# A change to a kernel

A Trainium2 kernel in Tile for eight cores. Each change is traced through the code before it is run; then its result is given, and at the end why.

## The inputs

From the reference program:

~~~python
D_MODEL = 2048
BATCH = 1
SEQ = 512
DEPTH = 1
CHUNK = 64
HEAD_DIM = 64
EPS = 1e-5
A_Q_HEADS = 16
A_KV_HEADS = 4
A_GROUP = A_Q_HEADS // A_KV_HEADS
A_WINDOW = 128
A_PREV_CHUNKS = A_WINDOW // CHUNK - 1
A_WIDTH = A_Q_HEADS * HEAD_DIM
A_KV_WIDTH = A_KV_HEADS * HEAD_DIM
B_HEADS = 16
B_PREV_CHUNKS = 8
B_REL_CLIP = 256
B_WIDTH = B_HEADS * HEAD_DIM
IN_WIDTH = A_WIDTH + 2 * A_KV_WIDTH + 3 * B_WIDTH
D_FF = 4 * D_MODEL
NEG_INF = -1e30
kernel_name = "gated_chunk_hybrid_swa_relbias_encoder"
_drawn_inputs = setup_float32
def setup_float32(seed: int = 0) -> dict:
    key = jax.random.key(0)
    ks = jax.random.split(key, 16)
    f32 = jnp.float32
    def w(k, shape, fan_in):
        return jax.random.normal(k, shape, f32) * (fan_in ** -0.5)
    return {
        "x": jax.random.normal(ks[0], (BATCH, SEQ, D_MODEL), f32),
        "norm_mix_g": 1.0 + 0.05 * jax.random.normal(ks[1], (DEPTH, D_MODEL), f32),
        "w_in": w(ks[2], (DEPTH, D_MODEL, IN_WIDTH), D_MODEL),
        "a_sinks": 0.5 * jax.random.normal(ks[3], (DEPTH, A_KV_HEADS, A_GROUP), f32),
        "b_rel_bias": 0.1 * jax.random.normal(ks[4], (DEPTH, B_HEADS, 2 * B_REL_CLIP + 1), f32),
        "w_branch_a": w(ks[5], (DEPTH, A_WIDTH, D_MODEL), A_WIDTH),
        "w_branch_b": w(ks[6], (DEPTH, B_WIDTH, D_MODEL), B_WIDTH),
        "w_gate": w(ks[7], (DEPTH, D_MODEL, 2 * D_MODEL), D_MODEL),
        "w_out": w(ks[8], (DEPTH, D_MODEL, D_MODEL), D_MODEL),
        "norm_mlp_g": 1.0 + 0.05 * jax.random.normal(ks[9], (DEPTH, D_MODEL), f32),
        "w_mlp_in": w(ks[10], (DEPTH, D_MODEL, D_FF), D_MODEL),
        "w_mlp_out": w(ks[11], (DEPTH, D_FF, D_MODEL), D_FF),
        "norm_final_g": 1.0 + 0.05 * jax.random.normal(ks[12], (D_MODEL,), f32),
    }
def setup_float32(seed=0):
    import zlib
    import numpy as np
    out = dict(_drawn_inputs(seed))
    spreads = {}
    factors = {'norm_mix_g': 4.055, 'a_sinks': 52.776, 'b_rel_bias': 8.0, 'norm_mlp_g': 2.921}
    for name, (base, spread) in spreads.items():
        noise = np.random.default_rng([zlib.crc32(name.encode()), seed]).standard_normal(out[name].shape)
        drawn = base * np.exp(spread * noise) if base else spread * noise
        out[name] = __import__('jax').numpy.asarray(drawn.astype(out[name].dtype))
    for name, factor in factors.items():
        out[name] = (out[name] * factor).astype(out[name].dtype)
    return out
def setup_inputs():
    return {k: jnp.asarray(v).astype(jnp.bfloat16) for k, v in setup_float32(0).items()}
~~~

## The kernel

This version passes the check below.

~~~python
import numpy as np
import concourse.bass as bass
import concourse.tile as tile
from concourse import mybir
from concourse.libnrt import PhysicalAddress, get_dma_mask_from_physical, logical_to_physical_core_id
dt = mybir.dt
BF, F32 = dt.bfloat16, dt.float32
AF = mybir.ActivationFunctionType
OP = mybir.AluOpType
AX = mybir.AxisListType
ALL = ("core_a", "core_b", "hbm")
NEG = -1.0e30
EPS = 1e-5
def input_shard_spec():
    return {
        "x": (None, ALL, None),
        "b_rel_bias": (None, ALL, None),
        "w_branch_a": (None, None, ALL),
        "w_branch_b": (None, None, ALL),
        "w_out": (None, None, ALL),
        "norm_mlp_g": (None, ALL),
        "w_mlp_in": (None, None, ALL),
        "w_mlp_out": (None, ALL, None),
    }
def _consts():
    import ml_dtypes
    p = np.arange(128)[:, None]
    q = np.arange(128)[None, :]
    j = np.arange(256)[None, :]
    ident = (p == q).astype(np.float32)
    grp = (p // 8 == q // 8).astype(np.float32)
    dist = np.abs(127 - p - j + 128).astype(np.float32)
    lo = np.where(p >= 64, 64, 128)
    mask = np.where((j >= lo) & (j < lo + 128), 0.0, NEG).astype(np.float32)
    strip = np.zeros((128, 135), np.float32)
    strip[:, 7:135:8] = (p % 16 == np.arange(16)[None, :])
    c = np.concatenate([ident, grp, dist, mask, strip], axis=1)
    slopes = (2.0 ** (-8.0 * np.arange(1, 17) / 16)).astype(np.float32)
    return c.astype(ml_dtypes.bfloat16), -slopes.reshape(1, 16)
def kernel(tc, ins, outs):
    nc = tc.nc
    out = outs[0]
    G = [list(range(8))]
    cnp, snp = _consts()
    c_dram = nc.inline_tensor(cnp, name="kconsts")
    s_dram = nc.inline_tensor(snp, name="kslopes")
    rext_d = nc.dram_tensor("rext_scratch", [2, 640], BF)
    x = ins["x"][0]
    w_in = ins["w_in"][0]
    w_gate = ins["w_gate"][0]
    from contextlib import ExitStack
    with ExitStack() as es:
        wp = es.enter_context(tc.sbuf_pool(name="wp", bufs=1))
        cp = es.enter_context(tc.sbuf_pool(name="cp", bufs=1))
        ap_ = es.enter_context(tc.sbuf_pool(name="actp", bufs=1))
        ps = es.enter_context(tc.psum_pool(name="ps", bufs=1))
        early = ExitStack()
        ep = early.enter_context(tc.sbuf_pool(name="ep", bufs=1))
        PE, SP, POOL = mybir.EngineType.PE, mybir.EngineType.SP, mybir.EngineType.Pool
        ACT, DVE = mybir.EngineType.Activation, mybir.EngineType.DVE
        es.enter_context(tc.manual_schedule(engines={PE, SP, POOL, ACT, DVE}))
        def acc(shape, dtype=F32):
            return ps.tile(shape, dtype, name="bank", tag="bank", bufs=8)
        SYNC = mybir.DependencyInfo(mybir.DependencyClass.Sync, mybir.DependencyReason.DATA)
        paced = []
        def paced_load(dst, src, lag=3):
            d = nc.sync.dma_start(out=dst, in_=src)
            if len(paced) >= lag:
                tc.add_manual_dep(d.ins, paced[-lag].ins.name, SYNC, reason="pace")
            paced.append(d)
        xown = ep.tile([64, 2048], BF, name="xown")
        cst = cp.tile([128, 903], BF, name="cst")
        nc.sync.dma_start(out=xown[:], in_=x[:, :])
        nc.scalar.dma_start(out=cst[:, 0:256], in_=c_dram[:, 0:256])
        pid = nc.sync.partition_id()
        pe_pid = nc.tensor.partition_id()
        ident = cst[:, 0:128]
        grow = cp.tile([18, 128], BF, name="grow")
        nc.gpsimd.dma_start(out=grow[0:16], in_=ins["norm_mix_g"].rearrange("o (k p) -> (o k) p", p=128))
        nc.gpsimd.dma_start(out=grow[16:18], in_=ins["norm_mlp_g"].rearrange("o (k p) -> (o k) p", p=128))
        kvo = (pid // 2) * 64
        col = [(0, kvo + 1024, 64), (64, kvo + 1280, 64), (128, pid * 128, 128), (256, pid * 128 + 2560, 128),
               (384, pid * 128 + 1536, 128), (512, pid * 128 + 3584, 128)]
        wv = w_in.rearrange("(s j p) c -> j p s c", s=4, j=4, p=128)
        win = [ep.tile([128, 4, 640], BF, name=f"win{j}") for j in range(4)]
        tab = ep.tile([2, 513], BF, name="tab")
        win_d = [[] for _ in range(4)]
        def load_win(j, after=None):
            for (d0, s0, n) in col:
                d = nc.sync.dma_start(out=win[j][:, :, d0:d0 + n], in_=wv[j][:, :, bass.ds(s0, n)])
                if after is not None:
                    tc.add_manual_dep(d.ins, after, SYNC, reason="pace")
                win_d[j].append(d.ins.name)
        load_win(0)
        warm = ep.tile([128, 512], BF, name="warm")
        nc.vector.memset(warm[:], 0.0)
        tiny = cp.tile([128, 1], F32, name="tiny")
        nc.vector.memset(tiny[:], 1.0)
        epst = cp.tile([128, 1], F32, name="epst")
        nc.vector.memset(epst[:], EPS)
        ones = ep.tile([128, 128], F32, name="ones")
        nc.vector.memset(ones[:], 1.0)
        nc.scalar.activation(tiny[:], tiny[:], AF.Sqrt)
        wps = acc([128, 512])
        for _ in range(5):
            nc.tensor.matmul(wps[:], lhsT=warm[:, 0:128], rhs=warm[:], start=True, stop=True)
        ss2 = cp.tile([64, 2], F32, name="ss2")
        junk = win[3][0:64].rearrange("p k c -> p (k c)")
        nc.scalar.activation(junk[:, 0:1024], xown[:, 0:1024], AF.Square, accum_out=ss2[:, 0:1])
        nc.vector.tensor_tensor_reduce(out=junk[:, 1024:2048], in0=xown[:, 1024:2048], in1=xown[:, 1024:2048], scale=1.0, scalar=0.0,
                                       op0=OP.mult, op1=OP.add, accum_out=ss2[:, 1:2])
        gps = acc([128, 18], BF)
        nc.tensor.transpose(gps[:], grow[:], ident[0:18, 0:18])
        xrp = acc([128, 16, 64], BF)
        for b in range(16):
            nc.tensor.transpose(xrp[:, b, :], xown[:, 128 * b:128 * b + 128], ident[0:64, 0:64])
        rs = cp.tile([64, 1], F32, name="rs")
        nc.vector.tensor_tensor(rs[:], ss2[:, 0:1], ss2[:, 1:2], op=OP.add)
        nc.scalar.activation(rs[:], rs[:], AF.Sqrt, scale=1.0 / 2048, bias=epst[0:64, 0:1])
        gT = cp.tile([128, 4, 4], F32, name="gT")
        nc.vector.tensor_copy(gT[:], gps[:, 0:16].rearrange("p (s j) -> p j s", j=4))
        xrv = xrp[:].rearrange("p (s j) t -> p j s t", j=4)
        xg = ep.tile([128, 4, 4, 64], F32, name="xg")
        def scale_g(j, a=0, b=4):
            nc.vector.tensor_tensor(xg[:, j, a:b], xrv[:, j, a:b], gT[:, j, a:b].unsqueeze(2).to_broadcast([128, b - a, 64]), op=OP.mult)
        nc.vector.reciprocal(rs[:], rs[:])
        mk = ep.tile([64, 64], F32, name="mk")
        nc.vector.tensor_scalar_mul(mk[:], ident[0:64, 0:64], rs[:, 0:1])
        scale_g(0, 0, 2)
        sps = acc([128, 64])
        nc.tensor.matmul(sps[:], lhsT=ones[0:64, :], rhs=mk[:], start=True, stop=True)
        for _ in range(4):
            nc.tensor.matmul(wps[:], lhsT=warm[:, 0:128], rhs=warm[:], start=True, stop=True)
        rt = ep.tile([128, 64], F32, name="rt")
        xnT = [ap_.tile([128, 8, 4, 64], BF, name=f"xnT{j}", tag="ag", bufs=8) for j in range(1, 4)]
        xn0 = ap_.tile([128, 2, 8, 2, 64], BF, name="xnT0", tag="ag", bufs=8)
        pieces = [(xn0[:, 0], 0, 0, 2), (xn0[:, 1], 0, 2, 4)] + [(xnT[j][:], j + 1, 0, 4) for j in range(3)]
        xrs = ep.tile([128, 16, 64], BF, name="xrs")
        with tc.collective(replica_groups=G, shared_outs=[t for t, _, _, _ in pieces], sems=5) as cc:
            for n, (dst, j, a, b) in enumerate(pieces):
                if n in (1, 2):
                    scale_g(j, a, b)
                o = ep.tile([128, b - a, 64], BF, name=f"xo{n}")
                eng, rr = (nc.vector, sps) if j < 2 else (nc.gpsimd, rt)
                d = eng.tensor_tensor(o[:], xg[:, j, a:b], rr[:].unsqueeze(1).to_broadcast([128, b - a, 64]), op=OP.mult)
                if j >= 2:
                    tc.add_manual_dep(d.ins, win_d[j - 1][3], SYNC, reason="pace")
                if n == 0:
                    gate_i = d.ins.name
                inc = cc.remote_dma_broadcast_einops(dst, o[:], remote_sem=cc.sems[n], repeat="R p k t -> S p R k t")
                cc.wait_inc(cc.sems[n], inc, acquire=[dst])
                if n == 2:
                    nc.scalar.copy(rt[:], sps[:])
                    nc.scalar.copy(xrs[:], xrp[:])
                    nc.scalar.activation(tiny[:], tiny[:], AF.Exp)
                    scale_g(2)
                    scale_g(3)
                    load_win(1, gate_i)
                    nc.sync.dma_start(out=tab[:], in_=ins["b_rel_bias"][0])
                    load_win(2)
        def xnp(j, k, r=slice(0, 8)):
            return xn0[:, k // 2, r, k % 2, :] if j == 0 else xnT[j - 1][:, r, k, :]
        load_win(3)
        nc.sync.dma_start(out=cst[:, 256:903], in_=c_dram[:, 256:903])
        gm = cp.tile([128, 2], F32, name="gm")
        nc.vector.tensor_copy(gm[:], gps[:, 16:18])
        gmh = cp.tile([128, 2], F32, name="gmh")
        nc.vector.tensor_scalar_mul(gmh[:], gm[:], 0.5)
        grpm = cp.tile([128, 128], F32, name="grpm")
        nc.vector.tensor_copy(grpm[:], cst[:, 128:256])
        slope = cp.tile([128, 2], F32, name="slope")
        nc.sync.dma_start(out=slope[:], in_=s_dram[:, bass.ds(pid * 2, 2)].to_broadcast([128, 2]))
        sink_b = cp.tile([128, 2], BF, name="sink_b")
        nc.sync.dma_start(out=sink_b[:], in_=ins["a_sinks"].rearrange("o a b -> o (a b)")[:, bass.ds(pid * 2, 2)].to_broadcast([128, 2]))
        wg = wp.tile([128, 16, 2, 256], BF, name="wg")
        for ab in range(2):
            for hf in range(4):
                paced_load(wg[:, 4 * hf:4 * hf + 4, ab, :],
                           w_gate[512 * hf:512 * hf + 512, bass.ds(pid * 256 + 2048 * ab, 256)].rearrange("(k p) c -> p k c", p=128), 3)
        wbr = wp.tile([128, 2, 8, 256], BF, name="wbr")
        for ab, wb_ in enumerate((ins["w_branch_a"], ins["w_branch_b"])):
            for hf in range(2):
                paced_load(wbr[:, ab, 4 * hf:4 * hf + 4], wb_[0, 512 * hf:512 * hf + 512].rearrange("(k p) c -> p k c", p=128))
        wo = wp.tile([128, 16, 256], BF, name="wo")
        for hf in range(4):
            paced_load(wo[:, 4 * hf:4 * hf + 4], ins["w_out"][0, 512 * hf:512 * hf + 512].rearrange("(k p) c -> p k c", p=128))
        gf = cp.tile([128, 256], BF, name="gf")
        wmi = wp.tile([128, 16, 1024], BF, name="wmi")
        for kk in range(16):
            paced_load(wmi[:, kk], ins["w_mlp_in"][0, 128 * kk:128 * kk + 128])
        wmo = wp.tile([128, 8, 2048], BF, name="wmo")
        def load_wmo(a, b, lag, after=None):
            for kk in range(a, b):
                paced_load(wmo[:, kk], ins["w_mlp_out"][0, 128 * kk:128 * kk + 128], lag)
                if after is not None:
                    tc.add_manual_dep(paced[-1].ins, after, SYNC, reason="pace")
        def xn(k):
            return xnp(k % 4, k // 4)
        rext = ep.tile([2, 640], BF, name="rext")
        nc.vector.tensor_copy(rext[:, 0:256], tab[:, 512:513].to_broadcast([2, 256]))
        nc.vector.tensor_copy(rext[:, 256:640], tab[:, 511:127:-1])
        nc.scalar.dma_start(out=rext_d[:, :], in_=rext[:])
        eb = cp.tile([128, 2, 512], BF, name="eb")
        for h in range(2):
            nc.scalar.dma_start(out=eb[:, h, :], in_=bass.AP(rext_d, 640 * h, [[1, 128], [1, 512]]))
        nc.gpsimd.memset(eb[64:128, :, 448:512], NEG)
        ea = cp.tile([128, 2, 256], F32, name="ea")
        for h in range(2):
            nc.vector.scalar_tensor_tensor(out=ea[:, h, :], in0=cst[:, 256:512], scalar=slope[:, h:h + 1], in1=cst[:, 512:768],
                                           op0=OP.mult, op1=OP.add)
        sink = cp.tile([128, 2], F32, name="sink")
        nc.vector.tensor_copy(sink[:], sink_b[:])
        qa = cp.tile([128, 2, 512], BF, name="qa")
        qb = cp.tile([128, 2, 512], BF, name="qb")
        ka = cp.tile([128, 512], BF, name="ka")
        kb = cp.tile([128, 2, 512], BF, name="kb")
        vaT = cp.tile([128, 512], BF, name="vaT")
        vbT = cp.tile([128, 512], BF, name="vbT")
        half = bass.ds((pe_pid % 2) * 4, 4)
        kvs = cp.tile([128, 2, 256], BF, name="kvs")
        accs = [acc([128, 256])] + [acc([128, 512]) for _ in range(4)]
        for j in range(4):
            wj = win[j]
            for kk in ((0, 2), (2, 4)) if j == 0 else ((0, 4),):
                for m in range(5):
                    for k in range(*kk):
                        nc.tensor.matmul(accs[m][:], lhsT=wj[:, k, 128 * m:128 * m + 128],
                                         rhs=xnp(j, k, half) if m == 0 else xnp(j, k), start=(j == 0 and k == 0), stop=(j == 3 and k == 3))
        pkv, pqa, pkb, pqb, pvb = accs
        def dup(dst, src):
            nc.scalar.mul(dst[0:64].rearrange("p (t q) -> p t q", q=128)[:, :, ::-1], src.rearrange("p (t q) -> p t q", q=128), 0.125)
            nc.vector.tensor_copy(dst[64:128], dst[0:64])
        def split(dst, src):
            nc.scalar.copy(dst[0:64], src)
            nc.vector.tensor_tensor(dst[64:128], src, dst[0:64], op=OP.subtract)
        with tc.collective(replica_groups=G, shared_outs=[ka[:], vaT[:]], sems=1, stream="kv") as cc:
            split(kvs[:, 0, :], pkv[0:64, :])
            nc.vector.tensor_copy(kvs[64:128, 1, :], pkv[64:128, :])
            for arm in tc.SwitchCoreId([POOL], n=128):
                me, base = arm.logical % 8, arm.logical - arm.logical % 8
                own = logical_to_physical_core_id(base + me, arm.node_id_4, trn_type="TRN2")
                cols = slice(256 * (me % 2), 256 * (me % 2) + 256)
                inc = 0
                for (o, i) in ((ka[:, cols], kvs[:, 0, :]), (vaT[64:128, cols], kvs[64:128, 1, :])):
                    for r in (me ^ 1, me):
                        dst = logical_to_physical_core_id(base + r, arm.node_id_4, trn_type="TRN2")
                        pa = PhysicalAddress.from_phys(dst, node_id=arm.node_id_4)
                        cc.remote_dma(o, i, remote_sem=cc.sems[0], pid=pa.pnc, routing_id=pa.rid,
                                      dma_engine_mask=get_dma_mask_from_physical(own, dst))
                        inc += bin(get_dma_mask_from_physical(dst, own)).count("1")
                cc.wait_inc(cc.sems[0], inc, acquire=[ka[:], vaT[:]])
        for h in range(2):
            dup(qa[:, h, :], pqa[64 * h:64 * h + 64, :])
        for h in range(2):
            split(kb[:, h, :], pkb[64 * h:64 * h + 64, :])
        for h in range(2):
            dup(qb[:, h, :], pqb[64 * h:64 * h + 64, :])
        nc.vector.tensor_copy(vbT[:], pvb[:])
        va = cp.tile([128, 4, 64], BF, name="va")
        vb = cp.tile([128, 4, 128], BF, name="vb")
        vaTs, vbTs = vaT, vbT
        def v_transposes():
            tva = acc([128, 4, 64], BF)
            for t in range(4):
                nc.tensor.transpose(tva[:, t, :], vaTs[64:128, 128 * t:128 * t + 128], cst[64:128, 64:128])
            nc.vector.tensor_copy(va[:], tva[:])
            tvb = acc([128, 4, 128], BF)
            for t in range(4):
                nc.tensor.transpose(tvb[:, t, :], vbTs[:, 128 * t:128 * t + 128], ident)
            nc.scalar.copy(vb[:], tvb[:])
        xT = cp.tile([128, 2, 512], BF, name="xT")
        xTv = xT[:].rearrange("p m (r t) -> p m r t", r=8)
        with tc.collective(replica_groups=G, shared_outs=[xT[:]], sems=1) as cc:
            inc = cc.remote_dma_broadcast_einops(xTv, xrs[:], remote_sem=cc.sems[0],
                                                 rearrange="R p (S m) t -> S p m R t")
            cc.wait_inc(cc.sems[0], inc, acquire=[xT[:]])
        xTg = cp.tile([128, 2, 512], F32, name="xTg")
        for m in range(2):
            nc.gpsimd.tensor_scalar_mul(xTg[:, m, :], xT[:, m, :], gm[:, m:m + 1])
        gate = ap_.tile([128, 2, 2, 512], BF, name="gate")
        def gate_steps():
            for m in range(2):
                for ab in range(2):
                    pg = acc([128, 512])
                    for k in range(16):
                        nc.tensor.matmul(pg[:], lhsT=wg[:, k, ab, 128 * m:128 * m + 128], rhs=xn(k), start=(k == 0), stop=(k == 15))
                        if k == 15:
                            nc.scalar.activation(gate[:, ab, m, :], pg[:], AF.Tanh, scale=0.5)
                        yield
        gs = gate_steps()
        def gates(n):
            for _ in range(n):
                next(gs, None)
        gates(9)
        early.close()
        att_stack = ExitStack()
        sp = att_stack.enter_context(tc.sbuf_pool(name="sp", bufs=2, reuse_waits="tile"))
        st = {}
        def score(t, i):
            if i == 0:
                st[t] = dict(mx=sp.tile([128, 4], F32, name="mx", bufs=4), sc=[], pT={})
            tok = slice(128 * t, 128 * t + 128)
            wa = 128 if t == 0 else 256
            w = wa if i < 2 else 128 * (t + 1)
            k0 = 128 * (t + 1) - wa
            mx = st[t]["mx"]
            h = i % 2
            q, e, ew = (qa, ea, 256) if i < 2 else (qb, eb, 512)
            rhs = ka[:, k0:k0 + w] if i < 2 else kb[:, h, 0:w]
            s_ps = acc([128, 512])
            nc.tensor.matmul(s_ps[:, 0:w], lhsT=q[:, h, tok], rhs=rhs, start=True, stop=True)
            s_sb = sp.tile([128, 512], F32, name="ssb", bufs=6)
            nc.vector.tensor_tensor_reduce(out=s_sb[:, 0:w], in0=s_ps[:, 0:w], in1=e[:, h, ew - w:ew], scale=1.0,
                                           scalar=sink[:, h:h + 1] if i < 2 else -3.0e38,
                                           op0=OP.add, op1=OP.max, accum_out=mx[:, i:i + 1])
            st[t]["sc"].append((s_sb, w))
        def exps(t):
            mx = st[t]["mx"]
            nm = sp.tile([128, 4], F32, name="nm", bufs=4)
            nc.vector.tensor_scalar_mul(nm[:], mx[:], -1.0)
            ds = sp.tile([128, 2], F32, name="dsink", bufs=4)
            nc.vector.tensor_tensor(ds[:], sink[:], nm[:, 0:2], op=OP.add)
            sm = sp.tile([128, 4], F32, name="sm", bufs=4)
            pbs = []
            for i in range(4):
                s_sb, w = st[t]["sc"][i]
                pb = sp.tile([128, 512], BF, name="pb", bufs=8)
                nc.scalar.activation(pb[:, 0:w], s_sb[:, 0:w], AF.Exp, bias=nm[:, i:i + 1], accum_out=sm[:, i:i + 1])
                pbs.append((pb, w // 128))
            esk = sp.tile([128, 2], F32, name="esk", bufs=4)
            nc.scalar.activation(esk[:], ds[:], AF.Exp)
            st[t].update(pb=pbs, sm=sm, esk=esk)
        def scores(t):
            for i in range(4):
                score(t, i)
            exps(t)
        def ptrans(t, i):
            pb, nb = st[t]["pb"][i]
            pT_ps = acc([128, 4, 128], BF)
            for b in range(nb):
                nc.tensor.transpose(pT_ps[:, b, :], pb[:, 128 * b:128 * b + 128], ident)
            pT = sp.tile([128, 4, 128], BF, name="pT", bufs=6)
            nc.vector.tensor_copy(pT[:, 0:nb, :], pT_ps[:, 0:nb, :])
            st[t]["pT"][i] = pT
            if i == 1:
                sm = st[t]["sm"]
                nc.vector.tensor_tensor(sm[:, 0:2], sm[:, 0:2], st[t]["esk"][:], op=OP.add)
            if i == 2:
                rinv = sp.tile([128, 4], F32, name="rinv", bufs=4)
                nc.vector.reciprocal(rinv[:], st[t]["sm"][:])
                st[t]["rinv"] = rinv
        def pv(t, i):
            if i == 0:
                st[t]["o"] = acc([128, 4, 64])
            o_ps, nb, h = st[t]["o"], st[t]["pb"][i][1], i % 2
            for b in range(nb):
                kt = t + 1 - nb + b
                v = va[:, kt, :] if i < 2 else vb[:, kt, 64 * h:64 * h + 64]
                nc.tensor.matmul(o_ps[:, i, :], lhsT=st[t]["pT"][i][:, b, :], rhs=v, start=(b == 0), stop=(b == nb - 1))
            if i == 3:
                rinv = st[t]["rinv"]
                o_sb = sp.tile([128, 4, 64], BF, name="o_sb")
                nc.vector.tensor_tensor(o_sb[:], o_ps[:], rinv[:].unsqueeze(2).to_broadcast([128, 4, 64]), op=OP.mult)
                st[t]["osb"] = o_sb
        attT = [ap_.tile([128, 8, 2, 128], BF, name=f"attT{t}", tag="ag", bufs=8) for t in range(4)]
        aos = [cp.tile([128, 2, 128], BF, name=f"ao{t}") for t in range(4)]
        def otrans(t):
            tpo = acc([128, 2, 128], BF)
            for b in range(2):
                nc.tensor.transpose(tpo[:, b, :], st[t]["osb"][:, 2 * b:2 * b + 2, :].rearrange("p a d -> p (a d)"), ident)
            nc.vector.tensor_copy(aos[t][:, :, ::-1], tpo[:])
        def send(cc, j, dst, src, repeat):
            inc = cc.remote_dma_broadcast_einops(dst, src, remote_sem=cc.sems[j], repeat=repeat)
            cc.wait_inc(cc.sems[j], inc, acquire=[dst])
        AGP = "R p m t -> S p R m t"
        score(0, 0)
        score(0, 1)
        gates(3)
        score(0, 2)
        score(0, 3)
        exps(0)
        gates(1)
        v_transposes()
        scores(1)
        gates(5)
        with tc.collective(replica_groups=G, shared_outs=[a[:] for a in attT], sems=4) as cc:
            for t in range(4):
                for i in range(4):
                    ptrans(t, i)
                    if i > 0:
                        pv(t, i - 1)
                    if t < 2:
                        score(t + 2, i)
                    gates((2, 2, 1, 3)[i])
                pv(t, 3)
                if t < 2:
                    exps(t + 2)
                gates(3)
                otrans(t)
                send(cc, t, attT[t][:], aos[t][:], AGP)
        gates(64)
        att_stack.close()
        sp = es.enter_context(tc.sbuf_pool(name="sp2", bufs=2, reuse_waits="tile"))
        mgT = [ap_.tile([128, 8, 2, 128], BF, name=f"mgT{t}", tag="ag", bufs=8) for t in range(4)]
        with tc.collective(replica_groups=G, shared_outs=[a[:] for a in mgT], sems=4) as cc:
            for t in range(4):
                yp = acc([128, 2, 2, 128])
                for ab in range(2):
                    for m in range(2):
                        for r in range(8):
                            nc.tensor.matmul(yp[:, ab, m, :], lhsT=wbr[:, ab, r, 128 * m:128 * m + 128],
                                             rhs=attT[t][:, r, ab, :], start=(r == 0), stop=(r == 7))
                gy = sp.tile([128, 2, 2, 128], F32, name="gy")
                for ab in range(2):
                    nc.vector.scalar_tensor_tensor(out=gy[:, ab], in0=gate[:, ab, :, 128 * t:128 * t + 128], scalar=1.0,
                                                   in1=yp[:, ab], op0=OP.add, op1=OP.mult)
                mo = cp.tile([128, 2, 128], BF, name=f"mo{t}")
                nc.vector.tensor_tensor(mo[:], gy[:, 0], gy[:, 1], op=OP.add)
                send(cc, t, mgT[t][:], mo[:], AGP)
        hgT = [ap_.tile([128, 8, 2, 128], BF, name=f"hgT{t}", tag="ag", bufs=8) for t in range(4)]
        hsend = cp.tile([128, 4, 256], BF, name="hsend")
        hbs = {}
        def htrans(t):
            tph = acc([128, 2, 128], BF)
            for m in range(2):
                nc.tensor.transpose(tph[:, m, :], hbs[t][:, m, :], ident)
            nc.scalar.copy(hsend[:, t, :].rearrange("p (m c) -> p m c", m=2), tph[:])
        with tc.collective(replica_groups=G, shared_outs=[a[:] for a in hgT], sems=4) as cc:
            for t in range(4):
                tok = slice(128 * t, 128 * t + 128)
                hp = acc([128, 2, 128])
                for m in range(2):
                    for k in range(16):
                        nc.tensor.matmul(hp[:, m, :], lhsT=wo[:, k, 128 * m:128 * m + 128], rhs=mgT[t][:, k // 2, k % 2, :],
                                         start=(k == 0), stop=(k == 15))
                if t > 0:
                    htrans(t - 1)
                ho = cp.tile([128, 2, 128], BF, name=f"ho{t}")
                for m in range(2):
                    nc.vector.scalar_tensor_tensor(out=ho[:, m, :], in0=hp[:, m, :], scalar=gmh[:, m:m + 1], in1=xTg[:, m, tok],
                                                   op0=OP.mult, op1=OP.add)
                hb = sp.tile([128, 2, 128], BF, name="hb")
                hb_last = nc.vector.scalar_tensor_tensor(out=hb[:], in0=hp[:], scalar=0.5, in1=xT[:, :, tok], op0=OP.mult, op1=OP.add)
                hbs[t] = hb
                send(cc, t, hgT[t][:], ho[:], AGP)
        load_wmo(0, 8, 3, hb_last.ins.name)
        nc.sync.dma_start(out=gf[:], in_=ins["norm_final_g"].rearrange("(o f n) -> o f n", f=8, o=1).to_broadcast([16, 8, 256]))
        hown = cp.tile([128, 4, 256], BF, name="hown")
        hss = cp.tile([128, 4], F32, name="hss")
        r2 = cp.tile([128, 4], F32, name="r2")
        vv = cp.tile([128, 4], F32, name="vv")
        hv = cp.tile([128, 2, 256], BF, name="hv")
        epsv = cp.tile([128, 1], F32, name="epsv")
        uTs, parts, reds, fins, fos = {}, {}, {}, {}, {}
        def mlp_in(t):
            uT = sp.tile([128, 8, 128], BF, name="uT")
            for hf in range(2):
                up = acc([128, 4, 128])
                for mm in range(4):
                    m = 4 * hf + mm
                    for k in range(16):
                        nc.tensor.matmul(up[:, mm, :], lhsT=wmi[:, k, 128 * m:128 * m + 128], rhs=hgT[t][:, k // 2, k % 2, :],
                                         start=(k == 0), stop=(k == 15))
                ur = sp.tile([128, 4, 128], F32, name="ur")
                nc.scalar.activation(ur[:], up[:], AF.Relu)
                nc.vector.tensor_tensor(uT[:, 4 * hf:4 * hf + 4, :], ur[:], ur[:], op=OP.mult)
            uTs[t] = uT
        def own_send():
            with tc.collective(replica_groups=G, shared_outs=[hown[:]], sems=1) as cc:
                inc = cc.remote_dma_broadcast_einops(hown[:], hsend[:], remote_sem=cc.sems[0], rearrange="R (S p) t n -> S (p R) t n")
                cc.wait_inc(cc.sems[0], inc, acquire=[hown[:]])
        def own_sq():
            for t in range(4):
                jk = sp.tile([128, 256], BF, name="jk")
                nc.scalar.activation(jk[:], hown[:, t, :], AF.Square, accum_out=hss[:, t:t + 1])
            sq = sp.tile([128, 1], F32, name="sq")
            nc.scalar.activation(sq[:], hss[:, 3:4], AF.Sqrt)
        def own_r2():
            hsp = acc([128, 4])
            nc.tensor.matmul(hsp[:], lhsT=grpm[:], rhs=hss[:], start=True, stop=True)
            nc.vector.tensor_scalar(out=vv[:], in0=hsp[:], scalar1=1.0 / 2048, scalar2=EPS, op0=OP.mult, op1=OP.add)
            nc.vector.reciprocal(r2[:], vv[:])
            nc.vector.tensor_scalar_mul(hv[:, 0, :], hown[:, 3, :], vv[:, 3:4])
            nc.vector.scalar_tensor_tensor(out=hv[:, 1, :], in0=hown[:, 3, :], scalar=vv[:, 3:4], in1=hv[:, 0, :], op0=OP.mult, op1=OP.subtract)
            nc.vector.tensor_scalar(out=epsv[:], in0=vv[:, 3:4], scalar1=vv[:, 3:4], scalar2=EPS, op0=OP.mult, op1=OP.mult)
        def mlp_out(t, mids={}, cc=None, slots=None, fin2=None):
            uT = uTs[t]
            part = sp.tile([128, 2048], BF, name="part")
            parts[t] = part
            for n in range(4):
                c0 = 512 * n
                w = 256 if cc is not None and n == 3 else 512
                for b in range(512 // w):
                    yp = acc([128, w])
                    for k in range(8):
                        if (n, k) in mids and b == 0:
                            mids[n, k]()
                        nc.tensor.matmul(yp[:], lhsT=uT[:, k, :], rhs=wmo[:, k, c0 + w * b:c0 + w * b + w], start=(k == 0), stop=(k == 7))
                    cols = slice(c0 + w * b, c0 + w * b + w)
                    if (n + b) % 2 == 0:
                        nc.scalar.copy(part[:, cols], yp[:])
                    else:
                        nc.vector.tensor_copy(part[:, cols], yp[:])
                    if cc is not None:
                        q = slots[n + b]
                        inc = cc.remote_dma_broadcast_einops(q[:], part[:, cols], remote_sem=cc.sems[n + b],
                                                             rearrange="R (S p) n -> S (R p) n")
                        cc.wait_inc(cc.sems[n + b], inc, acquire=[q[:]])
            if cc is not None:
                fin_out(2, cc, cc.sems[5], fin2)
        def reduce_scatter(t):
            red = sp.tile([128, 256], BF, name="red")
            with tc.collective(replica_groups=G, shared_outs=[red[:]], shared_ins=[parts[t][:]], sems=1, stream="rs") as cc:
                inc = cc.remote_dma_broadcast_einops(red[:], parts[t][:], remote_sem=cc.sems[0],
                                                     reduce="R (S p) (f n) -> S (p f) n", op=OP.add, sizes={"p": 16, "f": 8})
                cc.wait_inc(cc.sems[0], inc, acquire=[red[:]], acquire_for_writing=[parts[t][:]])
            reds[t] = red
        def sum_slots(slots, ns, red):
            for n in ns:
                for i in range(2 if n < 3 else 1):
                    f = 2 * n + i if n < 3 else 3 + n
                    nc.tensor.matmul(red[:], lhsT=cst[:, 775 - f:903 - f], rhs=slots[n][:, 256 * i:256 * i + 256],
                                     start=False, stop=(f == 7))
        def fin_h(t):
            hf_ = sp.tile([128, 256], F32, name="hfin")
            nc.vector.scalar_tensor_tensor(out=hf_[:], in0=reds[t][:], scalar=r2[:, t:t + 1], in1=hown[:, t, :], op0=OP.mult, op1=OP.add)
            jk = sp.tile([128, 256], BF, name="jk")
            fs = sp.tile([128, 1], F32, name="fs")
            nc.vector.tensor_tensor_reduce(out=jk[:], in0=hf_[:], in1=hf_[:], scale=1.0, scalar=0.0, op0=OP.mult, op1=OP.add, accum_out=fs[:])
            fins[t] = (hf_, fs)
        def fin_norm(t):
            hf_, fs = fins[t]
            fp_ = acc([128, 1])
            nc.tensor.matmul(fp_[:], lhsT=grpm[:], rhs=fs[:], start=True, stop=True)
            fr = sp.tile([128, 1], F32, name="fr")
            nc.scalar.activation(fr[:], fp_[:], AF.Sqrt, scale=1.0 / 2048, bias=epst[:, 0:1])
            nc.vector.reciprocal(fr[:], fr[:])
            fo = sp.tile([128, 256], BF, name="fo")
            nc.vector.scalar_tensor_tensor(out=fo[:], in0=hf_[:], scalar=fr[:, 0:1], in1=gf[:], op0=OP.mult, op1=OP.mult)
            fos[t] = fo
        def fin_last():
            jk = sp.tile([128, 256], BF, name="jk")
            fs = sp.tile([128, 1], F32, name="fs")
            nc.scalar.activation(jk[:], red[:], AF.Square, accum_out=fs[:])
            pg = sp.tile([128, 256], F32, name="pg", bufs=1)
            nc.vector.tensor_tensor(pg[:], red[:], gf[:], op=OP.mult)
            fp_ = acc([128, 1])
            nc.tensor.matmul(fp_[:], lhsT=grpm[:], rhs=fs[:], start=True, stop=True)
            fr = sp.tile([128, 1], F32, name="fr")
            nc.scalar.activation(fr[:], fp_[:], AF.Sqrt, scale=1.0 / 2048, bias=epsv[:, 0:1])
            nc.vector.reciprocal(fr[:], fr[:])
            fo = sp.tile([128, 256], BF, name="fo")
            fins[3] = nc.vector.tensor_scalar_mul(fo[:], pg[:], fr[:, 0:1])
            fos[3] = fo
        def fin_tile():
            return sp.tile([128, 8, 256], BF, name="fin")
        def fin_gather(t, cc, sem, fin):
            for arm in tc.SwitchCoreId([POOL], n=128):
                me = arm.logical % 8
                phys = [logical_to_physical_core_id(arm.logical - me + r, arm.node_id_4, trn_type="TRN2") for r in range(8)]
                own, dst = phys[me], phys[0]
                pa = PhysicalAddress.from_phys(dst, node_id=arm.node_id_4)
                cc.remote_dma(fin[:, me, :], fos[t][:], remote_sem=sem, pid=pa.pnc, routing_id=pa.rid,
                              dma_engine_mask=get_dma_mask_from_physical(own, dst))
                if me == 0:
                    cc.wait_inc(sem, sum(bin(get_dma_mask_from_physical(q, dst)).count("1") for q in phys), acquire=[fin[:]])
        def fin_out(t, cc, sem, fin):
            inc = cc.remote_dma_broadcast_einops(fin[:], fos[t][:], remote_sem=sem, repeat="R q n -> S q R n")
            cc.wait_inc(sem, inc, acquire=[fin[:]])
        def fin_store(t, fin):
            return nc.sync.dma_start(out=out[0, 128 * t:128 * t + 128, :].rearrange("(r p) (f n) -> (p f) r n", r=8, f=8), in_=fin[:])
        def fin_send(t):
            fin = fin_tile()
            if t == 3:
                nc.gpsimd.memset(fin[:], 0.0)
            with tc.collective(replica_groups=G, shared_outs=[fin[:]], sems=1, stream="fin") as cc:
                (fin_gather if t == 3 else fin_out)(t, cc, cc.sems[0], fin)
            fin_store(t, fin)
        mlp_in(0)
        htrans(3)
        own_send()
        mlp_in(1)
        own_sq()
        mlp_out(0, {(2, 0): own_r2})
        reduce_scatter(0)
        mlp_in(2)
        fin_h(0)
        mlp_out(1, {(2, 0): lambda: fin_norm(0)})
        fin_send(0)
        reduce_scatter(1)
        mlp_in(3)
        fin_h(1)
        mlp_out(2, {(2, 0): lambda: fin_norm(1)})
        fin_send(1)
        reduce_scatter(2)
        slots = [sp.tile([128, 512 if n < 3 else 256], BF, name=f"slot{n}", bufs=1) for n in range(5)]
        fin2 = fin_tile()
        def mid2():
            fin_h(2)
            fin_norm(2)
        with tc.collective(replica_groups=G, shared_outs=[q[:] for q in slots] + [fin2[:]], sems=6) as cc:
            mlp_out(3, {(3, 4): mid2}, cc, slots, fin2)
        red = acc([128, 256])
        reds[3] = red
        for c in range(2):
            nc.tensor.matmul(red[:], lhsT=ident, rhs=hv[:, c, :], start=(c == 0), stop=False)
        sum_slots(slots, (0, 1, 2, 3), red)
        sum_slots(slots, (4,), red)
        fin_last()
        d = fin_store(2, fin2)
        tc.add_manual_dep(d.ins, fins[3].ins.name, SYNC, reason='order')
        fin_send(3)
~~~

## The check

Each version is built for the chip and then run in the instruction-level simulator with its race detector on. The run must end, and the outputs must be finite and agree with the reference within bounds. A version can fail by a data race, a semaphore race, a deadlock, NaN or inf, wrong values, a read of memory that it has not written, or a refusal by the build. The simulator fills memory that was never written with NaN and refuses most reads of bytes that still belong to an earlier tile. Tile gives a tile its slot at its first write; tiles of one tag take their slots in the order in which the code first writes them, while other ready work may be reordered; a deadlock over slots is found when the kernel is built. The race detector takes semaphore waits and drains, with what follows from them, as order. Queue order serves between TensorE's matmuls and transposes, except in the row-tile case below; on another engine it does not order a compute instruction's write after an earlier compute instruction's read, whatever the distance. It also counts as data races, when nothing orders them, two engines on one PSUM bank and 32-partition quadrant, reads included; two matmuls from different row tiles of one tiling mode into one bank and quadrant; and two Pool instructions in which different Q7 cores both read or both write the same 16 partitions, the cores being counted from each operand's start partition. A wait on an engine's compute instruction covers its earlier compute instructions. Most reads of SBUF or PSUM bytes last written under another tensor's name are refused, padding included.

## Change 1, to the kernel above

~~~diff
--- before.py
+++ after.py
@@ -91,7 +91,12 @@
                 if after is not None:
                     tc.add_manual_dep(d.ins, after, SYNC, reason="pace")
                 win_d[j].append(d.ins.name)
-        load_win(0)
+        wg = wp.tile([128, 4, 4, 2, 256], BF, name="wg")
+        wgv = w_gate.rearrange("(s j p) c -> j p s c", s=4, j=4, p=128)
+        def wg_src(j, ab):
+            return wgv[j][:, :, bass.ds(pid * 256 + 2048 * ab, 256)]
+        for ab in range(2):
+            nc.sync.dma_start(out=wg[:, 0, :, ab, :], in_=wg_src(0, ab))
         warm = ep.tile([128, 512], BF, name="warm")
         nc.vector.memset(warm[:], 0.0)
         tiny = cp.tile([128, 1], F32, name="tiny")
@@ -102,23 +107,31 @@
         nc.vector.memset(ones[:], 1.0)
         nc.scalar.activation(tiny[:], tiny[:], AF.Sqrt)
         wps = acc([128, 512])
-        for _ in range(5):
+        for _ in range(3):
             nc.tensor.matmul(wps[:], lhsT=warm[:, 0:128], rhs=warm[:], start=True, stop=True)
-        ss2 = cp.tile([64, 2], F32, name="ss2")
-        junk = win[3][0:64].rearrange("p k c -> p (k c)")
-        nc.scalar.activation(junk[:, 0:1024], xown[:, 0:1024], AF.Square, accum_out=ss2[:, 0:1])
-        nc.vector.tensor_tensor_reduce(out=junk[:, 1024:2048], in0=xown[:, 1024:2048], in1=xown[:, 1024:2048], scale=1.0, scalar=0.0,
-                                       op0=OP.mult, op1=OP.add, accum_out=ss2[:, 1:2])
-        gps = acc([128, 18], BF)
-        nc.tensor.transpose(gps[:], grow[:], ident[0:18, 0:18])
+        xr0 = acc([128, 274], BF)
+        for b in range(4):
+            nc.tensor.transpose(xr0[:, 64 * b:64 * b + 64], xown[:, 512 * b:512 * b + 128], ident[0:64, 0:64])
+        nc.tensor.transpose(xr0[:, 256:274], grow[:], ident[0:18, 0:18])
         xrp = acc([128, 16, 64], BF)
         for b in range(16):
             nc.tensor.transpose(xrp[:, b, :], xown[:, 128 * b:128 * b + 128], ident[0:64, 0:64])
+        gT18 = cp.tile([128, 18], F32, name="gT18")
+        nc.vector.tensor_copy(gT18[:], xr0[:, 256:274])
+        gT = gT18[:, 0:16].rearrange("p (s j) -> p j s", j=4)
+        gm = gT18[:, 16:18]
+        x0v = xr0[:, 0:256].rearrange("p (s t) -> p s t", s=4)
+        raws = [ep.tile([128, 2, 64], BF, name=f"raw{n}") for n in range(2)]
+        for n in range(2):
+            raw_d = nc.vector.tensor_tensor(raws[n][:], x0v[:, 2 * n:2 * n + 2], gT[:, 0, 2 * n:2 * n + 2].unsqueeze(2).to_broadcast([128, 2, 64]), op=OP.mult)
+        ss2 = cp.tile([64, 2], F32, name="ss2")
+        junk = win[3][0:64].rearrange("p k c -> p (k c)")
+        nc.scalar.activation(junk[:, 0:1536], xown[:, 0:1536], AF.Square, accum_out=ss2[:, 0:1])
+        nc.vector.tensor_tensor_reduce(out=junk[:, 1536:2048], in0=xown[:, 1536:2048], in1=xown[:, 1536:2048], scale=1.0, scalar=0.0,
+                                       op0=OP.mult, op1=OP.add, accum_out=ss2[:, 1:2])
         rs = cp.tile([64, 1], F32, name="rs")
         nc.vector.tensor_tensor(rs[:], ss2[:, 0:1], ss2[:, 1:2], op=OP.add)
         nc.scalar.activation(rs[:], rs[:], AF.Sqrt, scale=1.0 / 2048, bias=epst[0:64, 0:1])
-        gT = cp.tile([128, 4, 4], F32, name="gT")
-        nc.vector.tensor_copy(gT[:], gps[:, 0:16].rearrange("p (s j) -> p j s", j=4))
         xrv = xrp[:].rearrange("p (s j) t -> p j s t", j=4)
         xg = ep.tile([128, 4, 4, 64], F32, name="xg")
         def scale_g(j, a=0, b=4):
@@ -126,35 +139,55 @@
         nc.vector.reciprocal(rs[:], rs[:])
         mk = ep.tile([64, 64], F32, name="mk")
         nc.vector.tensor_scalar_mul(mk[:], ident[0:64, 0:64], rs[:, 0:1])
-        scale_g(0, 0, 2)
+        scale_g(0)
         sps = acc([128, 64])
-        nc.tensor.matmul(sps[:], lhsT=ones[0:64, :], rhs=mk[:], start=True, stop=True)
         for _ in range(4):
             nc.tensor.matmul(wps[:], lhsT=warm[:, 0:128], rhs=warm[:], start=True, stop=True)
+        xraw = ap_.tile([128, 2, 8, 2, 64], BF, name="xraw", tag="ag", bufs=8)
+        rr = ap_.tile([128, 8, 128], F32, name="rr", tag="ag", bufs=8)
+        gpart = [acc([128, 512]) for _ in range(4)]
+        for n in range(2):
+            for g in range(4):
+                if n == 0 and g == 2:
+                    nc.tensor.matmul(sps[:], lhsT=ones[0:64, :], rhs=mk[:], start=True, stop=True)
+                for k in range(2 * n, 2 * n + 2):
+                    nc.tensor.matmul(gpart[g][:], lhsT=wg[:, 0, k, g % 2, 128 * (g // 2):128 * (g // 2) + 128],
+                                     rhs=xraw[:, k // 2, :, k % 2, :], start=(k == 0), stop=(k == 3))
         rt = ep.tile([128, 64], F32, name="rt")
         xnT = [ap_.tile([128, 8, 4, 64], BF, name=f"xnT{j}", tag="ag", bufs=8) for j in range(1, 4)]
         xn0 = ap_.tile([128, 2, 8, 2, 64], BF, name="xnT0", tag="ag", bufs=8)
         pieces = [(xn0[:, 0], 0, 0, 2), (xn0[:, 1], 0, 2, 4)] + [(xnT[j][:], j + 1, 0, 4) for j in range(3)]
         xrs = ep.tile([128, 16, 64], BF, name="xrs")
-        with tc.collective(replica_groups=G, shared_outs=[t for t, _, _, _ in pieces], sems=5) as cc:
+        gate = ap_.tile([128, 2, 2, 512], BF, name="gate")
+        with tc.collective(replica_groups=G, shared_outs=[xraw[:, 0], xraw[:, 1], rr[:, :, 0:64]] + [t for t, _, _, _ in pieces], sems=8) as cc:
+            for n in range(2):
+                inc = cc.remote_dma_broadcast_einops(xraw[:, n], raws[n][:], remote_sem=cc.sems[6 + n], repeat="R p k t -> S p R k t")
+                cc.wait_inc(cc.sems[6 + n], inc, acquire=[xraw[:, n]])
+            load_win(0, raw_d.ins.name)
             for n, (dst, j, a, b) in enumerate(pieces):
-                if n in (1, 2):
+                if n == 2:
                     scale_g(j, a, b)
                 o = ep.tile([128, b - a, 64], BF, name=f"xo{n}")
-                eng, rr = (nc.vector, sps) if j < 2 else (nc.gpsimd, rt)
-                d = eng.tensor_tensor(o[:], xg[:, j, a:b], rr[:].unsqueeze(1).to_broadcast([128, b - a, 64]), op=OP.mult)
+                eng, rw = (nc.vector, sps) if j < 2 else (nc.gpsimd, rt)
+                d = eng.tensor_tensor(o[:], xg[:, j, a:b], rw[:].unsqueeze(1).to_broadcast([128, b - a, 64]), op=OP.mult)
                 if j >= 2:
                     tc.add_manual_dep(d.ins, win_d[j - 1][3], SYNC, reason="pace")
                 if n == 0:
                     gate_i = d.ins.name
+                    nc.scalar.copy(rt[:], sps[:])
                 inc = cc.remote_dma_broadcast_einops(dst, o[:], remote_sem=cc.sems[n], repeat="R p k t -> S p R k t")
                 cc.wait_inc(cc.sems[n], inc, acquire=[dst])
+                if n == 1:
+                    inc = cc.remote_dma_broadcast_einops(rr[:, :, 0:64], rt[:], remote_sem=cc.sems[5], repeat="R p t -> S p R t")
+                    cc.wait_inc(cc.sems[5], inc, acquire=[rr[:, :, 0:64]])
                 if n == 2:
-                    nc.scalar.copy(rt[:], sps[:])
                     nc.scalar.copy(xrs[:], xrp[:])
                     nc.scalar.activation(tiny[:], tiny[:], AF.Exp)
                     scale_g(2)
                     scale_g(3)
+                    for g in range(4):
+                        nc.vector.tensor_tensor(gate[:, g % 2, g // 2].rearrange("p (r t) -> p r t", r=8),
+                                                gpart[g][:].rearrange("p (r t) -> p r t", r=8), rr[:, :, 0:64], op=OP.mult)
                     load_win(1, gate_i)
                     nc.sync.dma_start(out=tab[:], in_=ins["b_rel_bias"][0])
                     load_win(2)
@@ -162,8 +195,6 @@
             return xn0[:, k // 2, r, k % 2, :] if j == 0 else xnT[j - 1][:, r, k, :]
         load_win(3)
         nc.sync.dma_start(out=cst[:, 256:903], in_=c_dram[:, 256:903])
-        gm = cp.tile([128, 2], F32, name="gm")
-        nc.vector.tensor_copy(gm[:], gps[:, 16:18])
         gmh = cp.tile([128, 2], F32, name="gmh")
         nc.vector.tensor_scalar_mul(gmh[:], gm[:], 0.5)
         grpm = cp.tile([128, 128], F32, name="grpm")
@@ -172,11 +203,9 @@
         nc.sync.dma_start(out=slope[:], in_=s_dram[:, bass.ds(pid * 2, 2)].to_broadcast([128, 2]))
         sink_b = cp.tile([128, 2], BF, name="sink_b")
         nc.sync.dma_start(out=sink_b[:], in_=ins["a_sinks"].rearrange("o a b -> o (a b)")[:, bass.ds(pid * 2, 2)].to_broadcast([128, 2]))
-        wg = wp.tile([128, 16, 2, 256], BF, name="wg")
-        for ab in range(2):
-            for hf in range(4):
-                paced_load(wg[:, 4 * hf:4 * hf + 4, ab, :],
-                           w_gate[512 * hf:512 * hf + 512, bass.ds(pid * 256 + 2048 * ab, 256)].rearrange("(k p) c -> p k c", p=128), 3)
+        for j in range(1, 4):
+            for ab in range(2):
+                paced_load(wg[:, j, :, ab, :], wg_src(j, ab), 3)
         wbr = wp.tile([128, 2, 8, 256], BF, name="wbr")
         for ab, wb_ in enumerate((ins["w_branch_a"], ins["w_branch_b"])):
             for hf in range(2):
@@ -194,8 +223,6 @@
                 paced_load(wmo[:, kk], ins["w_mlp_out"][0, 128 * kk:128 * kk + 128], lag)
                 if after is not None:
                     tc.add_manual_dep(paced[-1].ins, after, SYNC, reason="pace")
-        def xn(k):
-            return xnp(k % 4, k // 4)
         rext = ep.tile([2, 640], BF, name="rext")
         nc.vector.tensor_copy(rext[:, 0:256], tab[:, 512:513].to_broadcast([2, 256]))
         nc.vector.tensor_copy(rext[:, 256:640], tab[:, 511:127:-1])
@@ -221,11 +248,10 @@
         accs = [acc([128, 256])] + [acc([128, 512]) for _ in range(4)]
         for j in range(4):
             wj = win[j]
-            for kk in ((0, 2), (2, 4)) if j == 0 else ((0, 4),):
-                for m in range(5):
-                    for k in range(*kk):
-                        nc.tensor.matmul(accs[m][:], lhsT=wj[:, k, 128 * m:128 * m + 128],
-                                         rhs=xnp(j, k, half) if m == 0 else xnp(j, k), start=(j == 0 and k == 0), stop=(j == 3 and k == 3))
+            for m in range(5):
+                for k in range(4):
+                    nc.tensor.matmul(accs[m][:], lhsT=wj[:, k, 128 * m:128 * m + 128],
+                                     rhs=xnp(j, k, half) if m == 0 else xnp(j, k), start=(j == 0 and k == 0), stop=(j == 3 and k == 3))
         pkv, pqa, pkb, pqb, pvb = accs
         def dup(dst, src):
             nc.scalar.mul(dst[0:64].rearrange("p (t q) -> p t q", q=128)[:, :, ::-1], src.rearrange("p (t q) -> p t q", q=128), 0.125)
@@ -277,14 +303,15 @@
         xTg = cp.tile([128, 2, 512], F32, name="xTg")
         for m in range(2):
             nc.gpsimd.tensor_scalar_mul(xTg[:, m, :], xT[:, m, :], gm[:, m:m + 1])
-        gate = ap_.tile([128, 2, 2, 512], BF, name="gate")
         def gate_steps():
             for m in range(2):
                 for ab in range(2):
                     pg = acc([128, 512])
-                    for k in range(16):
-                        nc.tensor.matmul(pg[:], lhsT=wg[:, k, ab, 128 * m:128 * m + 128], rhs=xn(k), start=(k == 0), stop=(k == 15))
+                    for k in range(4, 16):
+                        nc.tensor.matmul(pg[:], lhsT=wg[:, k // 4, k % 4, ab, 128 * m:128 * m + 128], rhs=xnp(k // 4, k % 4),
+                                         start=(k == 4), stop=(k == 15))
                         if k == 15:
+                            nc.vector.tensor_tensor(pg[:], pg[:], gate[:, ab, m, :], op=OP.add)
                             nc.scalar.activation(gate[:, ab, m, :], pg[:], AF.Tanh, scale=0.5)
                         yield
         gs = gate_steps()
~~~

### Trace

1. Hunks in diff order.
 - `load_win(0)` leaves its early place. `wg` becomes [128, 4, 4, 2, 256] and its j=0 slices load first on SP.
 - Warm matmuls drop from 5 to 3. `gps` is replaced by `xr0` (bank, bf16 [128, 274]), and `gT18` is added, with `gT` and `gm` as views of it. `raws[0..1]` are new. The `junk` split moves from 1024 to 1536.
 - `scale_g(0)` now covers all four groups. `xraw` and `rr` join tag `ag`. `gpart` takes four banks. A new matmul loop reads `wg[:, 0]` and `xraw`, with the `sps` matmul inside it.
 - The collective goes from 5 to 8 semaphores and from 5 to 8 shared outs. It sends the raws and `rt`, and `gate` is allocated early and filled from `gpart` times `rr`.
 - The separate `gm` copy goes. The paced `wg` loads cover j = 1..3, and `xn(k)` is removed.
 - The projection loop loses its half split for j=0. `gate_steps` runs k = 4..15 and adds `gate` into `pg`.

2. `wg` early load. `wgv` is `"(s j p) c -> j p s c"`, so row = 512s + 128j + p. `wg[:, 0, s, ab, :]` therefore holds K-tile 4s, and `wg[:, j, k]` holds K-tile 4k + j. `xnp(j, k)` holds x tile s=k, j=j, because `xrv` uses `(s j)`. In `gate_steps`, k=4 gives (1,0), k=9 gives (2,1) and k=15 gives (3,3): twelve pairs, all matching. Bytes per partition: 4·4·2·256·2 = 16384, equal to the old 16·2·256·2. Values and size agree.

3. `xr0`. Four transposes write columns 0..255 from `xown[:, 512 * b:512 * b + 128]`, which are K-tiles 0, 4, 8, 12. The fifth writes 256..273, starting at byte 512 with an even count of 18, so the paired 2-byte slots stay aligned. A total of 548 bytes fits one bank. Each transpose overwrites and nothing accumulates, so clearing the bits is harmless. `gT18` columns 0..15 viewed `"p (s j) -> p j s"` give the old `gT`, and columns 16:18 give the old `gm`. All of these are written before use.

4. `raws`: `x0v[:, 2n:2n+2]` is the only PSUM tensor input, the other is `gT` in SBUF, and the output is bf16 in SBUF. This is legal on VectorE. `junk[:, 0:1536]` and `[:, 1536:2048]` are written from the matching `xown` ranges, and `win[3]` holds 2560 columns; `load_win(3)` still comes later in the code. Sum of squares is still complete over 2048.

5. Banks. In code order `wps`, `xr0`, `xrp`, `sps` and `gpart` 0..3 make eight, equal to `bufs=8`. The next five are `accs`. `wps`, `xr0` and `sps` have last accesses before or inside the collective. `gpart` is read at n == 2 and `xrp` in the last `scale_g(3)`. Thus no bank has to wait for work traced behind the projection matmuls.

6. Tag `ag`. Sizes: `xraw` 2·8·2·64·2 = 4096 bytes, `rr` 8·128·4 = 4096, `xnT` 8·4·64·2 = 4096. Six tiles are live first, then `attT0` and `attT1` fill eight slots, and `attT2` and `attT3` take slots whose readers, the `gpart` matmuls and the `gate` products, are long past. On the counts alone, no cycle follows.

7. Who writes `xraw` before its first read? The only allocation line is `xraw = ap_.tile([128, 2, 8, 2, 64], BF, name="xraw", tag="ag", bufs=8)`, and a `tile()` call gives no slot and no data. The very next use is the loop with `rhs=xraw[:, k // 2, :, k % 2, :]`. By hand, n=0, g=0, k=0 reads `xraw[:, 0, :, 0, :]`; n=0, g=2 first issues `sps` and then reads k=0,1; n=1, g=3, k=3 reads `xraw[:, 1, :, 1, :]`. All sixteen matmuls are traced here.

8. Could a later line make these reads wait? The writers are `cc.remote_dma_broadcast_einops(xraw[:, n], raws[n][:], remote_sem=cc.sems[6 + n], ...)` with `cc.wait_inc(cc.sems[6 + n], inc, acquire=[xraw[:, n]])`. Both stand inside the `with tc.collective(...)` block, which opens after the loop. Tile derives read-after-write from the access history at each traced instruction; at the loop that history holds no write to `xraw`. The collective's writes become writes after reads: they wait for the matmuls, never the other way. No `add_manual_dep` names a `gpart` matmul. The suspicion stands on the printed lines.

9. Is the loop perhaps deferred until after the collective? It is plain Python, not a function called later or a generator such as `gate_steps`. PE is under `manual_schedule`, and the later projection matmuls follow in the code. No printed line moves it. In addition, `xraw` has no slot at those reads, since its first write comes later. If an address is nevertheless found, the bytes are unwritten and NaN-filled in the simulator.

10. What would the consequence be without an explicit refusal? NaN in `gpart`, then in `gate` and `pg`, then everywhere after. The first event is still the unwritten read itself. A builder refusal for a read of a slotless tile is conceivable; the Trainium skill does not say how that is treated.

11. Remaining places. `rr[:, :, 0:64]` is read by the `gate` products at n == 2, after its send and `wait_inc` at n == 1: ordered. `rt` is copied at n == 0, before its send. Semaphores 0..4, 5, 6 and 7 are each used once, within `sems=8`. `nc.vector.tensor_tensor(pg[:], pg[:], gate...)` has one PSUM input and a float32 PSUM output, which is legal, and TensorE's last write to that bank precedes it by a tracked dependency. Since `gate` holds the j=0 partial scaled per token, the sum would be right had `xraw` been present.

12. Weighing: the `xraw` read in step 7 precedes every write to the tile on every schedule. Nothing else found competes. The forecast is a failure by a read of memory never written, with a build refusal or NaN as the less likely labels for the same fault.

Verdict before the run: it reads memory that it has not written, or goes out of bounds (chance of passing: 4 in 100).

### Result

The version read memory that it had not written, or went out of bounds.

~~~text
concourse.bass_interp.WorkerFailure: Worker process crashed during simulation: 1 (exit code 1), 2 (exit code 1), 3 (exit code 1), 4 (exit code 1), 5 (exit code 1), 6 (exit code 1), 7 (exit code 1), 8 (exit code 1)
Worker 1 raised RuntimeError: Attempt to read data for sbuf tensor xraw_188 (id: 26) accessed memory that's uninitialized
(The other workers' errors are in this exception's `raised`, and on stderr.)
~~~

## Trying a fix

Steps 7 and 8 found this fault: the message's `xraw_188` is the tile `xraw`, and workers 1 to 8 fail alike. The `gpart` loop has to be traced after both `wait_inc` lines with `acquire=[xraw[:, n]]`; `rr`, `gate` and the pieces are already written first.

~~~diff
--- before.py
+++ after.py
@@ -147,11 +147,4 @@
         rr = ap_.tile([128, 8, 128], F32, name="rr", tag="ag", bufs=8)
         gpart = [acc([128, 512]) for _ in range(4)]
-        for n in range(2):
-            for g in range(4):
-                if n == 0 and g == 2:
-                    nc.tensor.matmul(sps[:], lhsT=ones[0:64, :], rhs=mk[:], start=True, stop=True)
-                for k in range(2 * n, 2 * n + 2):
-                    nc.tensor.matmul(gpart[g][:], lhsT=wg[:, 0, k, g % 2, 128 * (g // 2):128 * (g // 2) + 128],
-                                     rhs=xraw[:, k // 2, :, k % 2, :], start=(k == 0), stop=(k == 3))
         rt = ep.tile([128, 64], F32, name="rt")
         xnT = [ap_.tile([128, 8, 4, 64], BF, name=f"xnT{j}", tag="ag", bufs=8) for j in range(1, 4)]
@@ -165,4 +158,11 @@
                 cc.wait_inc(cc.sems[6 + n], inc, acquire=[xraw[:, n]])
             load_win(0, raw_d.ins.name)
+            for n in range(2):
+                for g in range(4):
+                    if n == 0 and g == 2:
+                        nc.tensor.matmul(sps[:], lhsT=ones[0:64, :], rhs=mk[:], start=True, stop=True)
+                    for k in range(2 * n, 2 * n + 2):
+                        nc.tensor.matmul(gpart[g][:], lhsT=wg[:, 0, k, g % 2, 128 * (g // 2):128 * (g // 2) + 128],
+                                         rhs=xraw[:, k // 2, :, k % 2, :], start=(k == 0), stop=(k == 3))
             for n, (dst, j, a, b) in enumerate(pieces):
                 if n == 2:
~~~

Each `gpart` matmul now follows the write of its half of `xraw` and waits for all eight senders. `sps` still precedes its readers, and no raw send depends on TensorE, so no cycle over cores appears. Eight banks and eight `ag` slots suffice as before. The remaining risks are a fault that the early stop hid, such as the bf16 partial in `gate` or the 18-row and 64-row transposes that share `xr0`. A pass is likely. Chance of passing: 80 in 100.

The patched version passed the check.

The pass confirms that the order of the trace was the fault; the patched version was not run on a chip. The patch cures it and drops none of the change's work. "no raw send depends on TensorE" is false: `raws` come from the `xr0` transposes, which stand earlier in its queue. Only worker 1's error text is printed, against "fail alike". The first-half matmuls could also stand between the two sends.

## Why change 1 failed

That the `gpart` matmuls read `xraw` before it was written follows from code order and the settled meaning of `wait_inc`: it holds no engine here, and of the accesses to its `acquire` buffers only the later ones wait for the count. Before the change, the first readers of pushed data were the projection matmuls, traced after the whole collective block. A chip would be harmed too: TensorE would multiply whatever bytes lay in SBUF, and `gate` would be wrong.

The trace in hindsight. The forecast was right, by the right cause. Steps 7 and 8 decided it.

Step 6 is unproved, not shown false, in "Six tiles are live first, then `attT0` and `attT1` fill eight slots, and `attT2` and `attT3` take slots": the tag `ag` holds `xraw`, `rr`, three `xnT` and `xn0`, which is six, so that count holds, but which slots `attT2` and `attT3` take the trace did not establish. The patched version keeps the same tiles and passes, so the tag does not deadlock there.

Step 10 left open whether a read of a slotless tile is refused by the build; the result shows that the program was built and the simulator refused the read. The read therefore had an address; the bytes there were unwritten, as step 9 allowed. The trace named no second fault, and the run of the patched version showed none.

To carry over. When a matmul or any other read is moved ahead to consume data pushed by other cores, check that it is traced after the collective's send and the `wait_inc` whose `acquire` names its operand, because that wait covers only later accesses.
